# A change to a kernel

A Trainium2 kernel in Tile for eight cores. Each change is traced through the code before it is run; then its result is given, and at the end why.

## The inputs

From the reference program:

~~~python
D_MODEL = 2048
BATCH = 1
SEQ = 256
DEPTH = 2
N_A_LAYERS = DEPTH // 2
N_B_LAYERS = DEPTH - N_A_LAYERS
GDN_HEADS = 16
GDN_DK = 128
GDN_DV = 128
GDN_QK_WIDTH = GDN_HEADS * GDN_DK
GDN_V_WIDTH = GDN_HEADS * GDN_DV
GDN_CONV_CH = 2 * GDN_QK_WIDTH + GDN_V_WIDTH
GDN_PROJ = GDN_CONV_CH + GDN_V_WIDTH + 2 * GDN_HEADS
CONV_WIDTH = 4
CHUNK = 64
GDN_EPS = 1e-6
DIFF_HEADS = 16
DIFF_DK = D_MODEL // DIFF_HEADS // 2
DIFF_DV = 2 * DIFF_DK
DIFF_Q_WIDTH = 2 * DIFF_HEADS * DIFF_DK
DIFF_V_WIDTH = DIFF_HEADS * DIFF_DV
Q_BLOCK = 128
SUBLN_EPS = 1e-5
D_FF = 4 * D_MODEL
ALPHA = (2 * DEPTH) ** 0.25
BETA = (8 * DEPTH) ** -0.25
LN_EPS = 1e-5
kernel_name = "yoco_gdn_diffattn_hybrid"
_drawn_inputs = setup_float32
def setup_float32(seed: int = 0) -> dict:
    key = jax.random.key(0)
    ks = jax.random.split(key, 16)
    nrm = lambda k, shape, scale: jax.random.normal(k, shape, jnp.float32) * scale
    x = nrm(ks[0], (BATCH, SEQ, D_MODEL), 1.0)
    gdn_w_in = nrm(ks[1], (N_A_LAYERS, D_MODEL, GDN_PROJ), D_MODEL ** -0.5)
    gdn_conv_w = nrm(ks[2], (N_A_LAYERS, CONV_WIDTH, GDN_CONV_CH), CONV_WIDTH ** -0.5)
    gdn_a_log = jnp.log(jax.random.uniform(ks[3], (N_A_LAYERS, GDN_HEADS), jnp.float32, 1.0, 16.0))
    dt = jnp.exp(jax.random.uniform(ks[4], (N_A_LAYERS, GDN_HEADS), jnp.float32, math.log(1e-3), math.log(1e-1)))
    gdn_dt_bias = dt + jnp.log(-jnp.expm1(-dt))
    gdn_norm_w = 1.0 + nrm(ks[5], (N_A_LAYERS, GDN_DV), 0.02)
    gdn_w_out = nrm(ks[6], (N_A_LAYERS, GDN_V_WIDTH, D_MODEL), GDN_V_WIDTH ** -0.5 * BETA)
    diff_w_q = nrm(ks[7], (N_B_LAYERS, D_MODEL, DIFF_Q_WIDTH), D_MODEL ** -0.5)
    diff_lambda = nrm(ks[8], (N_B_LAYERS, 4, DIFF_DK), 0.1)
    diff_subln_w = 1.0 + nrm(ks[9], (N_B_LAYERS, DIFF_DV), 0.02)
    diff_w_o = nrm(ks[10], (N_B_LAYERS, DIFF_V_WIDTH, D_MODEL), DIFF_V_WIDTH ** -0.5 * BETA)
    shared_w_kv = nrm(ks[11], (D_MODEL, DIFF_Q_WIDTH + DIFF_V_WIDTH), D_MODEL ** -0.5)
    mlp_w_up = nrm(ks[12], (DEPTH, D_MODEL, D_FF), D_MODEL ** -0.5)
    mlp_w_down = nrm(ks[13], (DEPTH, D_FF, D_MODEL), D_FF ** -0.5 * BETA)
    ln_g = 1.0 + nrm(ks[14], (DEPTH, 2, D_MODEL), 0.02)
    ln_b = nrm(ks[15], (DEPTH, 2, D_MODEL), 0.02)
    return {"x": x, "gdn_w_in": gdn_w_in, "gdn_conv_w": gdn_conv_w, "gdn_a_log": gdn_a_log,
            "gdn_dt_bias": gdn_dt_bias, "gdn_norm_w": gdn_norm_w, "gdn_w_out": gdn_w_out,
            "diff_w_q": diff_w_q, "diff_lambda": diff_lambda, "diff_subln_w": diff_subln_w,
            "diff_w_o": diff_w_o, "shared_w_kv": shared_w_kv, "mlp_w_up": mlp_w_up,
            "mlp_w_down": mlp_w_down, "ln_g": ln_g, "ln_b": ln_b}
def setup_float32(seed=0):
    import zlib
    import numpy as np
    out = dict(_drawn_inputs(seed))
    spreads = {}
    factors = {'gdn_norm_w': 8.0, 'diff_subln_w': 21.499}
    for name, (base, spread) in spreads.items():
        noise = np.random.default_rng([zlib.crc32(name.encode()), seed]).standard_normal(out[name].shape)
        drawn = base * np.exp(spread * noise) if base else spread * noise
        out[name] = __import__('jax').numpy.asarray(drawn.astype(out[name].dtype))
    for name, factor in factors.items():
        out[name] = (out[name] * factor).astype(out[name].dtype)
    return out
def setup_inputs():
    return {k: jnp.asarray(v).astype(jnp.bfloat16) for k, v in setup_float32(0).items()}
~~~

## The kernel

This version passes the check below.

~~~python
import math
import ml_dtypes
import numpy as np
import concourse.bass as bass
from concourse import mybir
BF = mybir.dt.bfloat16
F32 = mybir.dt.float32
ACT = mybir.ActivationFunctionType
ALU = mybir.AluOpType
AX = mybir.AxisListType
P = 128
KT = 16
ALPHA = 4.0 ** 0.25
LN_EPS = 1e-5
GDN_EPS = 1e-6
SUBLN_EPS = 1e-5
LAMBDA_INIT = 0.8 - 0.6 * math.exp(-0.3)
ALL = ("core_a", "core_b", "hbm")
GROUPS = [list(range(8))]
def input_shard_spec():
    return {
        "gdn_w_out": (None, None, ALL),
        "diff_w_q": (None, None, ALL),
        "diff_w_o": (None, None, ALL),
        "mlp_w_up": (None, None, ALL),
        "mlp_w_down": (None, ALL, None),
        "ln_g": (None, None, ALL),
        "ln_b": (None, None, ALL),
        "gdn_a_log": (None, ALL),
        "gdn_dt_bias": (None, ALL),
    }
def _constants():
    i = np.arange(P)
    lv = np.zeros((P, 7, P), np.float32)
    for n in range(7):
        b = 1 << n
        jj, ii = i[:, None], i[None, :]
        lv[:, n, :] = (jj // (2 * b) == ii // (2 * b)) & (ii % (2 * b) >= b) & (jj % (2 * b) < b)
    triu = (i[:, None] <= i[None, :]).astype(np.float32)
    ident = np.eye(P, dtype=np.float32)
    neg = np.where(i[None, :] <= i[:, None], 0.0, -1e30).astype(np.float32)
    bf = np.concatenate([lv.reshape(P, 7 * P), triu, ident, neg], axis=1).astype(ml_dtypes.bfloat16)
    f32 = np.concatenate([triu, ident], axis=1).astype(np.float32)
    return bf, f32
def kernel(tc, ins, outs):
    nc = tc.nc
    out = outs[0]
    cbf_np, cf_np = _constants()
    cbf_d = nc.inline_tensor(cbf_np, name="cbf_table")
    cf_d = nc.inline_tensor(cf_np, name="cf_table")
    from contextlib import ExitStack
    ET = mybir.EngineType
    SYNC = mybir.DependencyInfo(mybir.DependencyClass.Sync, mybir.DependencyReason.DATA)
    with ExitStack() as st:
        const = st.enter_context(tc.sbuf_pool(name="const", bufs=1))
        wpool = st.enter_context(tc.sbuf_pool(name="w", bufs=11))
        recv = st.enter_context(tc.sbuf_pool(name="recv", bufs=1))
        pmm = st.enter_context(tc.psum_pool(name="pmm", bufs=4))
        psm = st.enter_context(tc.psum_pool(name="psm", bufs=4))
        gst = st.enter_context(ExitStack())
        gp = gst.enter_context(tc.sbuf_pool(name="gdn", bufs=1))
        def mm_tile(dt=F32, cols=512):
            return pmm.tile([P, cols], dt, name="mm")
        def sm_tile(dt=F32, cols=512):
            return psm.tile([P, cols], dt, name="sm")
        hist = []
        def load(eng, o, i, keep=8):
            ins_ = eng.dma_start(out=o, in_=i)
            if keep and len(hist) >= keep:
                tc.add_manual_dep(ins_.ins, hist[-keep].ins.name, SYNC, reason="bounded prefetch")
            hist.append(ins_)
        cbf = const.tile([P, 10 * P], BF, name="cbf")
        identt = const.tile([P, P], BF, name="identt")
        nc.scalar.dma_start(out=identt[:], in_=cbf_d[:, 8 * P:9 * P])
        ident = identt[:]
        pidv = nc.scalar.partition_id()
        xinb = wpool.tile([P, 4096], BF, name="w")
        xin = [xinb[:, h * 2048:(h + 1) * 2048] for h in range(2)]
        for h in range(2):
            for q in range(2):
                load(nc.sync, xin[h][:, q * 1024:(q + 1) * 1024], ins["x"][0, h * P:(h + 1) * P, q * 1024:(q + 1) * 1024])
        wabn = const.tile([P, KT, 32], BF, name="wabn")
        nc.sync.dma_start(out=wabn[:], in_=ins["gdn_w_in"][0][:, 8192:8224].rearrange("(k p) c -> p k c", p=P))
        pid_sp = nc.sync.partition_id()
        cwn = const.tile([4, 3, 256], BF, name="cwn")
        nc.sync.dma_start(
            out=cwn[:],
            in_=ins["gdn_conv_w"][0].rearrange("j (s c) -> j s c", s=3)[:, :, bass.ds(pid_sp * 256, 256)])
        w_in = ins["gdn_w_in"][0]
        pidd = nc.vector.partition_id()
        cf = const.tile([P, 2 * P], F32, name="cf")
        nc.gpsimd.dma_start(out=cf[:], in_=cf_d[:, :])
        alog = const.tile([P, 2], BF, name="alog")
        dtb = const.tile([P, 2], BF, name="dtb")
        nc.gpsimd.dma_start(out=alog[:], in_=ins["gdn_a_log"][0, :].partition_broadcast(P))
        nc.gpsimd.dma_start(out=dtb[:], in_=ins["gdn_dt_bias"][0, :].partition_broadcast(P))
        nw = const.tile([P, P], BF, name="nw")
        sw = const.tile([P, P], BF, name="sw")
        nc.gpsimd.dma_start(out=nw[:], in_=ins["gdn_norm_w"][0, :].partition_broadcast(P))
        nc.gpsimd.dma_start(out=sw[:], in_=ins["diff_subln_w"][0, :].partition_broadcast(P))
        lp = const.tile([P, 4, 64], BF, name="lp")
        nc.gpsimd.dma_start(
            out=lp[:].rearrange("p a b -> p (a b)"),
            in_=ins["diff_lambda"][0].rearrange("a b -> (a b)").partition_broadcast(P))
        lnn = const.tile([8, 256], BF, name="lnn")
        nc.gpsimd.dma_start(out=lnn[0:4, :], in_=ins["ln_g"].rearrange("l s c -> (l s) c"))
        nc.gpsimd.dma_start(out=lnn[4:8, :], in_=ins["ln_b"].rearrange("l s c -> (l s) c"))
        lvmask = cbf[:, 0:7 * P].rearrange("p (l c) -> p l c", l=7)
        triu_b = cbf[:, 7 * P:8 * P]
        negm = cbf[:, 9 * P:10 * P]
        triu_f = cf[:, 0:P]
        ident_f = cf[:, P:2 * P]
        ones_f = const.tile([P, P], F32, name="ones_f")
        nc.vector.memset(ones_f[:], 1.0)
        onesD = const.tile([P, 1], BF, name="onesD")
        nc.vector.memset(onesD[:], 1.0 / 2048.0)
        nhalf = const.tile([P, 4], F32, name="nhalf")
        nc.vector.memset(nhalf[:], -0.5)
        epst = const.tile([P, 2], F32, name="epst")
        nc.vector.memset(epst[:, 0:1], 0.0)
        nc.vector.memset(epst[:, 1:2], LN_EPS / 8.0)
        def load_cols(src, c0, dyn, chunks=4, kt=KT, keep=2, eng=nc.sync):
            t = wpool.tile([P, 4096], BF, name="w")
            v = t[:].rearrange("p (k c) -> p k c", k=kt)
            ncol = 4096 // kt
            s = src[:, bass.ds((pidv if eng is nc.scalar else pid_sp) * ncol + c0, ncol)] if dyn else src[:, c0:c0 + ncol]
            s = s.rearrange("(k p) c -> p k c", p=P)
            step = kt // chunks
            for i in range(chunks):
                load(eng, v[:, i * step:(i + 1) * step, :], s[:, i * step:(i + 1) * step, :], keep)
            return v
        w_k = load_cols(w_in, 2048, True, keep=8, eng=nc.scalar)
        nc.sync.dma_start(out=cbf[:], in_=cbf_d[:, :])
        w_q, w_v, w_z = [load_cols(w_in, 2048 * s, True, keep=8) for s in (0, 2, 3)]
        xown_in = const.tile([P, 2, 256], BF, name="xown_in")
        nc.sync.dma_start(
            out=xown_in[:], in_=ins["x"][0, :, bass.ds(pid_sp * 256, 256)].rearrange("(h p) c -> p h c", p=P))
        w_out = load_cols(ins["gdn_w_out"][0], 0, False)
        up = [[load_cols(ins["mlp_w_up"][0], 256 * c, False) for c in range(4)], None]
        dn = [[load_cols(ins["mlp_w_down"][0], 512 * c, False, kt=8) for c in range(4)], None]
        wkv_k = load_cols(ins["shared_w_kv"], 0, True)
        wq = load_cols(ins["diff_w_q"][0], 0, False)
        wkv_v = load_cols(ins["shared_w_kv"], 2048, True)
        wo = load_cols(ins["diff_w_o"][0], 0, False)
        up[1] = [load_cols(ins["mlp_w_up"][1], 256 * c, False) for c in range(4)]
        dn[1] = [load_cols(ins["mlp_w_down"][1], 512 * c, False, kt=8) for c in range(4)]
        names = ["o", "s1", "x1", "a1", "s2", "x2", "o2", "s3", "x3", "a2", "s4", "fin"]
        alias = {"o2": "o", "x3": "x1", "a2": "a1", "fin": "o"}
        rb = {}
        for h in range(2):
            for n in names:
                if n in alias:
                    rb[n, h] = rb[alias[n], h]
                    continue
                shp, dt = ([P, 8, 2], F32) if n[0] == "s" else ([P, 8, 260 if n[0] == "x" else 256], BF)
                rb[n, h] = recv.tile(shp, dt, name=f"r_{n}{h}")
        cc = st.enter_context(tc.collective(
            replica_groups=GROUPS, shared_outs=[rb[n, h][:] for h in range(2) for n in names if n not in alias],
            sems=len(rb)))
        sem = {key: cc.sems[i] for i, key in enumerate(rb)}
        st.enter_context(tc.manual_schedule(engines={ET.PE, ET.DVE, ET.Activation, ET.Pool}))
        def send(key, src):
            cc.remote_dma_broadcast_einops(rb[key][:], src, remote_sem=sem[key], repeat="R p f -> S p R f")
        def send_a2a(key, src):
            cc.remote_dma_broadcast_einops(rb[key][:], src, remote_sem=sem[key], rearrange="R p S f -> S p R f")
        def recvd(key):
            cc.wait_inc(sem[key], 16, acquire=[rb[key][:]])
            return rb[key]
        warm = const.tile([P, 1], F32, name="warm")
        nc.scalar.activation(warm[:], ones_f[:, 0:1], ACT.Softplus)
        xT = gp.tile([P, KT, 256], BF, name="xT")
        n = 0
        for h in range(2):
            for g in range(4):
                ps = mm_tile(BF, 1024)
                for q in range(4):
                    k = 4 * g + q
                    nc.tensor.transpose(ps[:, q * P:(q + 1) * P], xin[h][:, k * P:(k + 1) * P], ident)
                cp = nc.vector.tensor_copy if n % 2 else nc.scalar.copy
                cp(xT[:, 4 * g:4 * g + 4, h * P:(h + 1) * P], ps[:, 0:512].rearrange("p (q c) -> p q c", q=4))
                n += 1
        def flat(ap):
            return ap.rearrange("p u c -> p (u c)")
        gps = sm_tile()
        for h in range(2):
            for k in range(KT):
                nc.tensor.matmul(gps[:, 32 * h:32 * h + 32], xT[:, k, h * P:(h + 1) * P], wabn[:, k, :],
                                 start=(k == 0), stop=(k == KT - 1))
        gs = gp.tile([P, 64], F32, name="gs")
        nc.vector.tensor_copy(gs[:], gps[:, 0:64])
        g4 = [P, 2, 2]
        gv = gs[:].rearrange("p (h c) -> p h c", h=2)
        av = gp.tile(g4, F32, name="av")
        nc.vector.tensor_tensor(av[:], gv[:, :, bass.ds(pidd * 2 + 16, 2)],
                                dtb[:].unsqueeze(1).to_broadcast(g4), op=ALU.add)
        bv = gp.tile(g4, F32, name="bv")
        nc.vector.tensor_copy(bv[:], gv[:, :, bass.ds(pidd * 2, 2)])
        spl = gp.tile(g4, F32, name="spl")
        nc.scalar.activation(spl[:], av[:], ACT.Softplus)
        ea = const.tile([P, 2], F32, name="ea")
        nc.scalar.activation(ea[:], alog[:], ACT.Exp)
        g = gp.tile([P, 4], F32, name="g")
        nc.vector.scalar_tensor_tensor(g[:].rearrange("p (h c) -> p h c", h=2), spl[:], -1.0,
                                       ea[:].unsqueeze(1).to_broadcast(g4), op0=ALU.mult, op1=ALU.mult)
        grow = gp.tile([P, 4, P], F32, name="grow")
        nc.vector.tensor_copy(grow[:], g[:].unsqueeze(2).to_broadcast([P, 4, P]))
        ps = sm_tile(BF, 1024)
        for s in range(3):
            for t in range(2):
                i = 2 * s + t
                nc.tensor.transpose(ps[:, 4 * i:4 * i + 4], cwn[:, s, t * P:(t + 1) * P], ident[0:4, 0:4])
        cw = const.tile([P, 6, 4], F32, name="cw")
        nc.vector.tensor_copy(cw[:].rearrange("p a b -> p (a b)"), ps[:, 0:24])
        diag = gp.tile([P, 6, 4, P], BF, name="diag")
        def make_diag(s, eng=nc.vector):
            for t in range(2):
                for j in range(4):
                    eng.tensor_scalar(diag[:, 2 * s + t, j, :], ident, cw[:, 2 * s + t, j:j + 1], None, op0=ALU.mult)
        make_diag(1)
        make_diag(0)
        pbuf = gp.tile([P, 6, 259], BF, name="pbuf")
        nc.vector.memset(pbuf[:, :, 0:3], 0.0)
        def proj(s, w):
            ps = mm_tile()
            for t in range(2):
                for k in range(KT):
                    nc.tensor.matmul(ps[:, t * 256:(t + 1) * 256], w[:, k, t * P:(t + 1) * P], xT[:, k, :],
                                     start=(k == 0), stop=(k == KT - 1))
                    if k % 4 == 3 and k < KT - 1:
                        yield
                cp = nc.vector.tensor_copy if t else nc.scalar.copy
                cp(pbuf[:, 2 * s + t, 3:259], ps[:, t * 256:(t + 1) * 256])
                yield
        sl = {}
        def conv(s):
            ps = mm_tile()
            for hd in range(2):
                for h in range(2):
                    u = 2 * h + hd
                    for j in range(4):
                        nc.tensor.matmul(ps[:, u * P:(u + 1) * P], pbuf[:, 2 * s + hd, h * P + j:h * P + j + P],
                                         diag[:, 2 * s + hd, j, :], start=(j == 0), stop=(j == 3))
                if hd == 0:
                    yield
            th = gp.tile([P, 512], F32, name="th")
            nc.scalar.activation(th[:], ps[:], ACT.Tanh, scale=0.5)
            t = gp.tile([P, 4, P], BF, name=f"sl{s}")
            nc.vector.scalar_tensor_tensor(t[:].rearrange("p u c -> p (u c)"), th[:], 1.0, ps[:], op0=ALU.add, op1=ALU.mult)
            sl[s] = t
            yield
        def sumsq(s, scale, eps, nm):
            ss = gp.tile([P, 4], F32, name="ss" + nm)
            junk = gp.tile([P, 4, P], BF, name="junk")
            for u in range(4):
                if u % 2:
                    nc.vector.scalar_tensor_tensor(junk[:, u, :], sl[s][:, u, :], scale, sl[s][:, u, :],
                                                   op0=ALU.mult, op1=ALU.mult, accum_out=ss[:, u:u + 1])
                else:
                    nc.scalar.activation(junk[:, u, :], sl[s][:, u, :], ACT.Square, scale=scale ** 0.5, accum_out=ss[:, u:u + 1])
            r = gp.tile([P, 4], F32, name="r" + nm)
            nc.gpsimd.tensor_scalar(r[:], ss[:], eps, None, op0=ALU.add)
            nc.gpsimd.tensor_tensor(r[:], r[:], nhalf[:, 0:4], op=ALU.pow)
            return r
        def run(gen):
            for _ in gen:
                pass
        kT = gp.tile([P, 4, 2, P], BF, name="kT")
        qn = gp.tile([P, 6, P], BF, name="qn")
        qT = gp.tile([P, 6, P], BF, name="qT")
        vb = gp.tile([P, 4, P], BF, name="vb")
        kx = gp.tile([P, 4, P], BF, name="kx")
        AT = gp.tile([P, 4, P], BF, name="AT")
        rqe = gp.tile([P, 2], F32, name="rqe")
        nwh = const.tile([P, P], BF, name="nwh")
        zw = {}
        def z_gen(h):
            zps = mm_tile()
            for k in range(KT):
                nc.tensor.matmul(zps[:, 0:256], xT[:, k, h * P:(h + 1) * P], w_z[:, k, :],
                                 start=(k == 0), stop=(k == KT - 1))
                if k % 4 == 3 and k < KT - 1:
                    yield
            zt = gp.tile([P, 256], F32, name=f"zt{h}")
            nc.scalar.activation(zt[:], zps[:, 0:256], ACT.Tanh, scale=0.5)
            yield
            nc.vector.scalar_tensor_tensor(zt[:], zt[:], 1.0, zps[:, 0:256], op0=ALU.add, op1=ALU.mult)
            zw[h] = gp.tile([P, 2, P], BF, name=f"zw{h}")
            nc.vector.tensor_tensor(zw[h][:], zt[:].rearrange("p (h c) -> p h c", h=2),
                                    nwh[:].unsqueeze(1).to_broadcast([P, 2, P]), op=ALU.mult)
        def filler():
            yield from proj(0, w_q)
            yield from conv(0)
            rq = sumsq(0, float(P), P * 4 * GDN_EPS, "q")
            yield from proj(2, w_v)
            nc.vector.tensor_tensor(rqe[:], rq[:, 2:4], eg[:, 2:4], op=ALU.mult)
            for u in range(4):
                nc.vector.tensor_scalar(qn[:, u, :], sl[0][:, u, :], rq[:, u:u + 1], None, op0=ALU.mult)
            for d in range(2):
                nc.vector.tensor_scalar(qn[:, 4 + d, :], sl[0][:, 2 + d, :], rqe[:, d:d + 1], None, op0=ALU.mult)
            nc.gpsimd.tensor_scalar(nwh[:], nw[:], 0.5, None, op0=ALU.mult)
            yield from conv(2)
            tp = sm_tile(BF, 1024)
            for i in range(6):
                nc.tensor.transpose(tp[:, i * P:(i + 1) * P], qn[:, i, :], ident)
            nc.vector.tensor_copy(flat(qT[:]), tp[:, 0:768])
            yield
            for u in range(4):
                nc.vector.tensor_scalar(vb[:, u, :], sl[2][:, u, :], hb[:, u:u + 1], None, op0=ALU.mult)
            zg = z_gen(0)
            next(zg)
            yield
            at_ = sm_tile()
            for u in range(4):
                nc.tensor.matmul(at_[:, u * P:(u + 1) * P], kT[:, u, 0, :], qT[:, u, :], start=True, stop=True)
            nc.vector.tensor_tensor(flat(AT[:]), at_[:], flat(mdec[:]), op=ALU.mult)
            yield
            yield from zg
            yield from z_gen(1)
        fl = filler()
        def fill(n):
            for _ in range(n):
                next(fl, None)
        run(proj(1, w_k))
        gq = sm_tile()
        nc.tensor.matmul(gq[:, 0:4], triu_f, g[:], start=True, stop=True)
        nc.tensor.matmul(gq[:, 4:8], ones_f[:], g[:], start=True, stop=True)
        G = gp.tile([P, 8], F32, name="G")
        nc.vector.tensor_copy(G[:], gq[:, 0:8])
        gl = gp.tile([P, 4], F32, name="gl")
        nc.vector.tensor_tensor(gl[:], G[:, 4:8], G[:, 0:4], op=ALU.subtract)
        gr = sm_tile()
        for u in range(4):
            nc.tensor.matmul(gr[:, u * P:(u + 1) * P], grow[:, u, :], triu_f, start=True, stop=True)
        dec = gp.tile([P, 4, P], F32, name="dec")
        for u in range(4):
            nc.vector.tensor_scalar(dec[:, u, :], gr[:, u * P:(u + 1) * P], G[:, u:u + 1], 0.0,
                                    op0=ALU.subtract, op1=ALU.min)
        run(conv(1))
        edec = gp.tile([P, 4, P], BF, name="edec")
        nc.scalar.activation(edec[:], dec[:], ACT.Exp)
        tb = gp.tile(g4, F32, name="tb")
        nc.scalar.activation(tb[:], bv[:], ACT.Tanh, scale=0.5)
        eg = gp.tile([P, 8], F32, name="eg")
        nc.scalar.activation(eg[:, 0:4], G[:, 0:4], ACT.Exp)
        nc.scalar.activation(eg[:, 4:8], gl[:], ACT.Exp)
        fill(2)
        rk = sumsq(1, 1.0, 4 * GDN_EPS, "k")
        beta = gp.tile([P, 4], F32, name="beta")
        nc.vector.tensor_scalar(beta[:], tb[:].rearrange("p h c -> p (h c)"), 1.0, 0.5, op0=ALU.add, op1=ALU.mult)
        hb = gp.tile([P, 4], F32, name="hb")
        nc.vector.tensor_scalar(hb[:], beta[:], 0.5, None, op0=ALU.mult)
        mdec = gp.tile([P, 4, P], BF, name="mdec")
        nc.vector.tensor_tensor(mdec[:], edec[:], triu_b.unsqueeze(1).to_broadcast([P, 4, P]), op=ALU.mult)
        mdec0 = gp.tile([P, 4, P], BF, name="mdec0")
        nc.vector.tensor_tensor(mdec0[:], mdec[:], lvmask[:, 0, :].unsqueeze(1).to_broadcast([P, 4, P]), op=ALU.mult)
        fill(4)
        rkb = gp.tile([P, 4], F32, name="rkb")
        nc.vector.tensor_tensor(rkb[:], rk[:], beta[:], op=ALU.mult)
        rkx = gp.tile([P, 4], F32, name="rkx")
        kn = gp.tile([P, 4, 2, P], BF, name="kn")
        kTf = kT[:].rearrange("p u i c -> p (u i c)")
        tp = sm_tile(BF, 1024)
        ua = sm_tile()
        U = gp.tile([P, 4, P], BF, name="U")
        Ul = gp.tile([P, 7, 4, P], BF, name="Ul")
        E0 = gp.tile([P, 4, P], BF, name="E0")
        D0 = gp.tile([P, 4, P], BF, name="D0")
        for u in range(4):
            nc.vector.tensor_scalar(kn[:, u, 0, :], sl[1][:, u, :], rk[:, u:u + 1], None, op0=ALU.mult)
            nc.scalar.activation(kn[:, u, 1, :], sl[1][:, u, :], ACT.Copy, scale=rkb[:, u:u + 1])
        nc.vector.tensor_tensor(rkx[:, 0:2], rk[:, 0:2], eg[:, 4:6], op=ALU.mult)
        nc.vector.tensor_tensor(rkx[:, 2:4], rkb[:, 2:4], eg[:, 2:4], op=ALU.mult)
        for u in range(4):
            nc.gpsimd.tensor_scalar(kx[:, u, :], sl[1][:, u, :], rkx[:, u:u + 1], None, op0=ALU.mult)
        make_diag(2, nc.gpsimd)
        fill(1)
        for u in range(4):
            for i in range(2):
                nc.tensor.transpose(tp[:, (2 * u + i) * P:(2 * u + i + 1) * P], kn[:, u, i, :], ident)
        nc.scalar.copy(kTf[:, 0:512], tp[:, 0:512])
        nc.vector.tensor_copy(kTf[:, 512:1024], tp[:, 512:1024])
        fill(1)
        for u in range(4):
            nc.tensor.matmul(ua[:, u * P:(u + 1) * P], kT[:, u, 0, :], kT[:, u, 1, :], start=True, stop=True)
        def half(t, h):
            return flat(t[:, 2 * h:2 * h + 2, :])
        for h in range(2):
            nc.vector.tensor_tensor(half(Ul[:, 0], h), ua[:, 256 * h:256 * h + 256], half(mdec0, h), op=ALU.mult)
        fill(2)
        dps = sm_tile(BF, 1024)
        for u in range(4):
            nc.tensor.transpose(dps[:, u * P:(u + 1) * P], Ul[:, 0, u, :], ident)
        nc.vector.tensor_tensor(flat(U[:]), ua[:], flat(mdec[:]), op=ALU.mult)
        for h in range(2):
            nc.vector.tensor_tensor(D0[:, 2 * h:2 * h + 2, :], ident.unsqueeze(1).to_broadcast([P, 2, P]),
                                    dps[:, 256 * h:256 * h + 256].rearrange("p (u c) -> p u c", u=2), op=ALU.subtract)
            if h == 0:
                nc.vector.tensor_tensor(Ul[:, 1], U[:], lvmask[:, 1, :].unsqueeze(1).to_broadcast([P, 4, P]), op=ALU.mult)
        nc.vector.tensor_tensor(E0[:], ident.unsqueeze(1).to_broadcast([P, 4, P]), Ul[:, 0], op=ALU.subtract)
        for n in range(2, 7):
            eng = nc.vector if n < 3 else nc.gpsimd
            eng.tensor_tensor(Ul[:, n], U[:], lvmask[:, n, :].unsqueeze(1).to_broadcast([P, 4, P]), op=ALU.mult)
        E = {h: E0[:, 2 * h:2 * h + 2, :] for h in range(2)}
        D = {h: D0[:, 2 * h:2 * h + 2, :] for h in range(2)}
        def inv_level(n):
            Pm, de, ee = {}, {}, {}
            for h in range(2):
                pp = sm_tile()
                for d in range(2):
                    nc.tensor.matmul(pp[:, d * P:(d + 1) * P], Ul[:, n, 2 * h + d, :], D[h][:, d, :], start=True, stop=True)
                Pm[h] = gp.tile([P, 2, P], BF, name=f"Pm{h}")
                nc.scalar.activation(flat(Pm[h][:]), pp[:, 0:256], ACT.Copy, scale=-1.0)
            fill(1)
            for h in range(2):
                if n < 6:
                    de = sm_tile()
                    for d in range(2):
                        nc.tensor.matmul(de[:, d * P:(d + 1) * P], E[h][:, d, :], Pm[h][:, d, :], start=True, stop=True)
                    D2 = gp.tile([P, 2, P], BF, name=f"D{h}_{n % 2}")
                    nc.vector.tensor_tensor(flat(D2[:]), flat(D[h]), de[:, 0:256], op=ALU.add)
                    D[h] = D2[:]
            for h in range(2):
                ee = sm_tile()
                for d in range(2):
                    dst = ee[:, d * P:(d + 1) * P]
                    nc.tensor.matmul(dst, ident, E[h][:, d, :], start=True, stop=False)
                    nc.tensor.matmul(dst, Pm[h][:, d, :], E[h][:, d, :], start=False, stop=True)
                E2 = gp.tile([P, 2, P], BF, name=f"E{h}_{n % 2}")
                (nc.vector.tensor_copy if n == 6 and h == 0 else nc.scalar.copy)(flat(E2[:]), ee[:, 0:256])
                E[h] = E2[:]
        fill(1)
        for n in range(1, 7):
            inv_level(n)
            fill(1)
        def rms_og(pool, o_ps, zwt, eps):
            junk = pool.tile([P, P], BF, name="rjunk")
            ss = pool.tile([P, 2], F32, name="rss")
            for hd in range(2):
                nc.scalar.activation(junk[:], o_ps[:, hd * P:(hd + 1) * P], ACT.Square,
                                     scale=P ** -0.5, accum_out=ss[:, hd:hd + 1])
            r = pool.tile([P, 2], F32, name="rrr")
            nc.gpsimd.tensor_scalar(r[:], ss[:], eps, None, op0=ALU.add)
            nc.gpsimd.tensor_tensor(r[:], r[:], nhalf[:, 0:2], op=ALU.pow)
            og = pool.tile([P, 2, P], BF, name="rog")
            for hd in range(2):
                nc.vector.scalar_tensor_tensor(og[:, hd, :], o_ps[:, hd * P:(hd + 1) * P], r[:, hd:hd + 1],
                                               zwt[:, hd, :], op0=ALU.mult, op1=ALU.mult)
            return og
        def rms_T(og, payload):
            pt = sm_tile(BF, 1024)
            for hd in range(2):
                nc.tensor.transpose(pt[:, hd * P:(hd + 1) * P], og[:, hd, :], ident)
            nc.vector.tensor_copy(payload, pt[:, 0:256])
        vnA, vnB = sm_tile(), mm_tile()
        for d in range(2):
            nc.tensor.matmul(vnA[:, d * P:(d + 1) * P], E[0][:, d, :], vb[:, d, :], start=True, stop=True)
        wp = sm_tile()
        for d in range(2):
            nc.tensor.matmul(wp[:, d * P:(d + 1) * P], kx[:, 2 + d, :], E[1][:, d, :], start=True, stop=True)
        vnew = gp.tile([P, 4, P], BF, name="vnew")
        nc.vector.tensor_copy(flat(vnew[:, 0:2, :]), vnA[:, 0:256])
        nwT = gp.tile([P, 2, P], BF, name="nwT")
        nc.scalar.activation(flat(nwT[:]), wp[:, 0:256], ACT.Copy, scale=-1.0)
        fill(1)
        sps = sm_tile()
        for d in range(2):
            nc.tensor.matmul(sps[:, d * P:(d + 1) * P], kx[:, d, :], vnew[:, d, :], start=True, stop=True)
        oA = sm_tile()
        for d in range(2):
            nc.tensor.matmul(oA[:, d * P:(d + 1) * P], AT[:, d, :], vnew[:, d, :], start=True, stop=True)
        S = gp.tile([P, 2, P], BF, name="S")
        nc.scalar.copy(flat(S[:]), sps[:, 0:256])
        payA = gp.tile([P, 256], BF, name="payA")
        fill(1)
        for d in range(2):
            nc.tensor.matmul(vnB[:, d * P:(d + 1) * P], E[1][:, d, :], vb[:, 2 + d, :], start=True, stop=False)
            nc.tensor.matmul(vnB[:, d * P:(d + 1) * P], nwT[:, d, :], S[:, d, :], start=False, stop=True)
        nc.vector.tensor_copy(flat(vnew[:, 2:4, :]), vnB[:, 0:256])
        fill(2)
        oB = mm_tile()
        for d in range(2):
            dst = oB[:, d * P:(d + 1) * P]
            nc.tensor.matmul(dst, AT[:, 2 + d, :], vnew[:, 2 + d, :], start=True, stop=False)
            nc.tensor.matmul(dst, qT[:, 4 + d, :], S[:, d, :], start=False, stop=True)
        fill(3)
        rms_T(rms_og(gp, oA, zw[0], GDN_EPS), payA[:])
        send(("o", 0), payA[:])
        fill(20)
        payB = gp.tile([P, 256], BF, name="payB")
        rms_T(rms_og(gp, oB, zw[1], GDN_EPS), payB[:])
        send(("o", 1), payB[:])
        lpm = const.tile([P, 2, 64], F32, name="lpm")
        nc.gpsimd.tensor_tensor(lpm[:], lp[:, 0::2, :], lp[:, 1::2, :], op=ALU.mult)
        swl = const.tile([P, P], BF, name="swl")
        nc.gpsimd.tensor_scalar(swl[:], sw[:], 1.0 - LAMBDA_INIT, None, op0=ALU.mult)
        xo = const.tile([P, 2, 256], BF, name="xo")
        ps = sm_tile(BF, 1024)
        for h in range(2):
            for t in range(2):
                nc.tensor.transpose(ps[:, (2 * h + t) * P:(2 * h + t + 1) * P], xown_in[:, h, t * P:(t + 1) * P], ident)
        nc.vector.tensor_copy(xo[:].rearrange("p h c -> p (h c)"), ps[:, 0:512])
        ps = sm_tile(BF, 1024)
        for t in range(2):
            nc.tensor.transpose(ps[:, 8 * t:8 * t + 8], lnn[:, t * P:(t + 1) * P], ident[0:8, 0:8])
        lnp = const.tile([P, 2, 8], F32, name="lnp")
        nc.vector.tensor_copy(lnp[:].rearrange("p a b -> p (a b)"), ps[:, 0:16])
        agn = const.tile([P, 2, 4], F32, name="agn")
        nc.vector.tensor_scalar(agn[:], lnp[:, :, 0:4], ALPHA, None, op0=ALU.mult)
        pays = {}
        for i in range(3):
            for h in range(2):
                pays[i, h] = const.tile([P, 2, 130], BF, name=f"ypay{i}{h}")
                nc.gpsimd.tensor_copy(pays[i, h][:, :, 128:129], lnp[:, :, i:i + 1])
                nc.gpsimd.tensor_copy(pays[i, h][:, :, 129:130], lnp[:, :, 4 + i:5 + i])
        xog = const.tile([P, 2, 256], BF, name="xog")
        for t in range(2):
            nc.vector.tensor_scalar(xog[:, :, t * P:(t + 1) * P], xo[:, :, t * P:(t + 1) * P], agn[:, t, 0:1], None,
                                    op0=ALU.mult)
        lps = const.tile([P, 2], F32, name="lps")
        nc.vector.tensor_reduce(lps[:], lpm[:], axis=AX.X, op=ALU.add)
        lpe = const.tile([P, 2], F32, name="lpe")
        nc.scalar.activation(lpe[:], lps[:], ACT.Exp)
        neglam = const.tile([P, 1], F32, name="neglam")
        nc.vector.tensor_tensor(neglam[:], lpe[:, 1:2], lpe[:, 0:1], op=ALU.subtract)
        nc.vector.tensor_scalar(neglam[:], neglam[:], -LAMBDA_INIT, None, op0=ALU.add)
        gst.close()
        sb = st.enter_context(tc.sbuf_pool(name="sb", bufs=2))
        def ln_send(h, idx, psrc, res, resg, xkey):
            if resg is not None:
                pay = pays[idx, h]
                for t in range(2):
                    nc.vector.scalar_tensor_tensor(pay[:, t, 0:128], psrc[:, t * P:(t + 1) * P], lnp[:, t, idx:idx + 1],
                                                   resg[:, t * P:(t + 1) * P], op0=ALU.mult, op1=ALU.add)
                send((xkey, h), pay[:].rearrange("p t c -> p (t c)"))
            y = sb.tile([P, 256], BF, name="y")
            nc.vector.scalar_tensor_tensor(y[:], res, ALPHA, psrc, op0=ALU.mult, op1=ALU.add)
            y2 = sb.tile([P, 256], BF, name="y2")
            nc.scalar.activation(y2[:], y[:], ACT.Square)
            return y, y2
        def ln_part(h, idx, yy):
            sp = sm_tile()
            for c, src in enumerate(yy):
                for t in range(2):
                    nc.tensor.matmul(sp[:, c:c + 1], src[:, t * P:(t + 1) * P], onesD[:], start=(t == 0), stop=(t == 1))
            stt = sb.tile([P, 2], F32, name="stt")
            nc.vector.tensor_tensor(stt[:], sp[:, 0:2], epst[:], op=ALU.add)
            send((f"s{idx + 1}", h), stt[:])
        def ln_stats(h, idx):
            sall = recvd((f"s{idx + 1}", h))
            mv = sb.tile([P, 2], F32, name="mv")
            nc.vector.tensor_reduce(mv[:], sall[:].rearrange("p r s -> p s r"), axis=AX.X, op=ALU.add)
            nm = sb.tile([P, 1], F32, name="nm")
            nc.vector.tensor_scalar(nm[:], mv[:, 0:1], -1.0, None, op0=ALU.mult)
            var = sb.tile([P, 1], F32, name="var")
            nc.vector.scalar_tensor_tensor(var[:], mv[:, 0:1], nm[:], mv[:, 1:2], op0=ALU.mult, op1=ALU.add)
            rn = sb.tile([P, 2, P], F32, name="rn")
            r1 = sb.tile([P, 2], F32, name="r1")
            nc.gpsimd.tensor_tensor(r1[:, 0:1], var[:], nhalf[:, 0:1], op=ALU.pow)
            nc.vector.tensor_tensor(r1[:, 1:2], r1[:, 0:1], nm[:], op=ALU.mult)
            nc.vector.tensor_copy(rn[:], r1[:].unsqueeze(2).to_broadcast([P, 2, P]))
            return rn
        def ln_bcast(rn):
            bp = sm_tile()
            for c in range(2):
                nc.tensor.matmul(bp[:, c * P:(c + 1) * P], rn[:, c, :], ident_f, start=True, stop=True)
            bs = sb.tile([P, 2, P], F32, name="bs")
            nc.scalar.copy(bs[:].rearrange("p a c -> p (a c)"), bp[:, 0:256])
            return bs
        def ln_own(h, idx, bs, keep):
            q2 = sb.tile([P, 2, P], F32, name="q2")
            t1 = sb.tile([P, 2, P], F32, name="t1")
            for t in range(2):
                nc.scalar.activation(q2[:, t, :], bs[:, 1, :], ACT.Identity, scale=lnp[:, t, idx:idx + 1],
                                     bias=lnp[:, t, 4 + idx:5 + idx])
            nc.vector.tensor_tensor(t1[:], pays[idx, h][:, :, 0:128], bs[:, 0:1, :].to_broadcast([P, 2, P]), op=ALU.mult)
            xo_ = sb.tile([P, 256], BF, name=f"x{idx}own")
            nc.vector.tensor_tensor(xo_[:].rearrange("p (t c) -> p t c", t=2), t1[:], q2[:], op=ALU.add)
            xg_ = sb.tile([P, 256], BF, name=f"x{idx}ownG")
            for t in range(2):
                nc.vector.tensor_scalar(xg_[:, t * P:(t + 1) * P], xo_[:, t * P:(t + 1) * P], agn[:, t, idx + 1:idx + 2],
                                        None, op0=ALU.mult)
            keep[h] = (xo_, xg_)
        def last_ln(h, y, rn):
            bp = sm_tile()
            for c in range(2):
                nc.tensor.matmul(bp[:, c * P:(c + 1) * P], rn[:, c, :], ident_f, start=True, stop=True)
            t1 = sb.tile([P, 2, P], F32, name="t1")
            nc.vector.tensor_tensor(t1[:], y[:].rearrange("p (t c) -> p t c", t=2),
                                    bp[:, 0:P].unsqueeze(1).to_broadcast([P, 2, P]), op=ALU.mult)
            t2 = sb.tile([P, 2, P], F32, name="q2")
            nc.vector.tensor_tensor(t2[:], t1[:], bp[:, P:2 * P].unsqueeze(1).to_broadcast([P, 2, P]), op=ALU.add)
            xo_ = sb.tile([P, 256], BF, name="x3own")
            for t in range(2):
                nc.vector.tensor_scalar(xo_[:, t * P:(t + 1) * P], t2[:, t, :], lnp[:, t, 3:4], lnp[:, t, 7:8],
                                        op0=ALU.mult, op1=ALU.add)
            tp = sm_tile(BF, 1024)
            for t in range(2):
                nc.tensor.transpose(tp[:, t * P:(t + 1) * P], xo_[:, t * P:(t + 1) * P], ident)
            fp = sb.tile([P, 256], BF, name="fpay")
            nc.vector.tensor_copy(fp[:], tp[:, 0:256])
            send(("fin", h), fp[:])
            f = recvd(("fin", h))
            nc.sync.dma_start(out=out[0, h * P:(h + 1) * P, :].rearrange("p (r c) -> p r c", r=8), in_=f[:])
        coefs = {}
        def folded(h, xkey):
            xa = recvd((xkey, h))
            nrhs = 130 if h == 0 else 128
            def rhs(k):
                return xa[:, k // 2, (k % 2) * 130:(k % 2) * 130 + nrhs]
            return rhs, nrhs
        def fold_cols(h, key, ps, n):
            v = ps[:, 0:n * 130].rearrange("p (n c) -> p n c", n=n) if h == 0 else \
                ps[:, 0:n * 128].rearrange("p (n c) -> p n c", n=n)
            if h == 0:
                t = const.tile([P, n, 2], F32, name=f"cf_{key}")
                nc.scalar.copy(t[:], v[:, :, 128:130])
                coefs[key] = t
            return v[:, :, 0:128], coefs[key]
        def denorm(v, cft, n, bs, tag):
            q = sb.tile([P, n, P], BF, name="q_" + tag)
            for i in range(n):
                nc.scalar.activation(q[:, i, :], bs[:, 1, :], ACT.Identity, scale=cft[:, i, 0:1], bias=cft[:, i, 1:2])
            m1 = sb.tile([P, n, P], F32, name="m_" + tag)
            nc.vector.tensor_tensor(m1[:], v, bs[:, 0:1, :].to_broadcast([P, n, P]), op=ALU.mult)
            return m1, q
        def out_proj(h, w, okey):
            o = recvd((okey, h))
            ps = mm_tile()
            for t in range(2):
                for k in range(KT):
                    nc.tensor.matmul(ps[:, t * P:(t + 1) * P], w[:, k, t * P:(t + 1) * P],
                                     o[:, k // 2, (k % 2) * P:(k % 2 + 1) * P], start=(k == 0), stop=(k == KT - 1))
            return ps
        def mlp(h, l, idx, xkey, akey, rn, keep):
            rhs, nr = folded(h, xkey)
            hT = sb.tile([P, 8, P], BF, name="hT")
            bs = None
            for lo, hi in ((0, 3), (3, 6), (6, 8)):
                n = hi - lo
                ps = mm_tile()
                for f in range(n):
                    ft = lo + f
                    for k in range(KT):
                        nc.tensor.matmul(ps[:, f * nr:(f + 1) * nr], up[l][ft // 2][:, k, (ft % 2) * P:(ft % 2 + 1) * P],
                                         rhs(k), start=(k == 0), stop=(k == KT - 1))
                if bs is None:
                    bs = ln_bcast(rn)
                v, cft = fold_cols(h, f"up{l}{lo}", ps, n)
                m1, q = denorm(v, cft, n, bs, f"u{n}")
                nc.vector.tensor_tensor(m1[:], m1[:], q[:], op=ALU.add)
                nc.vector.scalar_tensor_tensor(hT[:, lo:hi, :], m1[:], 0.0, m1[:], op0=ALU.max, op1=ALU.mult)
                if lo == 3:
                    ln_own(h, idx, bs, keep)
                yield
            pay = sb.tile([P, 8, 256], BF, name="apay")
            for c in range(4):
                ps = mm_tile()
                for f in range(4):
                    for k in range(8):
                        nc.tensor.matmul(ps[:, f * P:(f + 1) * P], dn[l][c][:, k, f * P:(f + 1) * P], hT[:, k, :],
                                         start=(k == 0), stop=(k == 7))
                nc.scalar.copy(pay[:, 2 * c, :], ps[:, 0:256])
                nc.vector.tensor_copy(pay[:, 2 * c + 1, :], ps[:, 256:512])
                if c == 3:
                    send_a2a((akey, h), pay[:])
                yield
        def fold(h, akey):
            a = recvd((akey, h))
            ps = sm_tile()
            for r in range(8):
                nc.tensor.matmul(ps[:, 0:256], ident, a[:, r, :], start=(r == 0), stop=(r == 7))
            return ps
        kTs = const.tile([P, 2, 256], BF, name="kTs")
        vs = const.tile([P, 2, 256], BF, name="vs")
        qz = {}
        for h in range(2):
            qz[h] = const.tile([P, 2, 2, P], BF, name=f"qz{h}")
            nc.gpsimd.memset(qz[h][:], 0.0)
        def attn_proj(h, w):
            rhs, nr = frhs[h]
            ps = mm_tile()
            for t in range(2):
                for k in range(KT):
                    nc.tensor.matmul(ps[:, t * nr:(t + 1) * nr], w[:, k, t * P:(t + 1) * P], rhs(k),
                                     start=(k == 0), stop=(k == KT - 1))
            return ps
        frhs = {}
        def attn_k(h):
            frhs[h] = folded(h, "x2")
            return attn_proj(h, wkv_k)
        def attn(h, rn, psk, keep):
            def proj_T(w):
                return attn_proj(h, w)
            psq = proj_T(wq)
            bs = ln_bcast(rn)
            v, cft = fold_cols(h, "k", psk, 2)
            m1, q = denorm(v, cft, 2, bs, "u2")
            nc.vector.tensor_tensor(kTs[:, :, h * P:(h + 1) * P], m1[:], q[:], op=ALU.add)
            v, cft = fold_cols(h, "q", psq, 2)
            m1, q = denorm(v, cft, 2, bs, "u2")
            nc.vector.tensor_tensor(qz[h][0:64, :, 0, :], m1[0:64], q[0:64], op=ALU.add)
            nc.vector.tensor_tensor(qz[h][64:128, :, 1, :], m1[64:128], q[64:128], op=ALU.add)
            yield
            psv = proj_T(wkv_v)
            v, cft = fold_cols(h, "v", psv, 2)
            m1, q = denorm(v, cft, 2, bs, "u2")
            vT = sb.tile([P, 2, P], BF, name="vT")
            nc.vector.tensor_tensor(vT[:], m1[:], q[:], op=ALU.add)
            yield
            nk = (h + 1) * P
            pm = sb.tile([P, 2, 2, 256], BF, name="pm")
            mx = sb.tile([P, 4], F32, name="mx")
            sm = sb.tile([P, 4], F32, name="sms")
            nb = sb.tile([P, 4], F32, name="nb")
            ri = sb.tile([P, 2, 2], F32, name="ri")
            at = sb.tile([P, 2, 256], BF, name="at")
            t1 = sb.tile([P, 2, 256], BF, name="at1")
            sps = []
            for hd in range(2):
                ps = sm_tile()
                sps.append(ps)
                for c in range(2):
                    d = ps[:, c * 256:c * 256 + nk]
                    nc.tensor.matmul(d, qz[h][:, hd, c, :], kTs[:, hd, 0:nk], start=True, stop=False)
                    nc.tensor.matmul(ps[:, c * 256 + nk - P:c * 256 + nk], ident, negm, start=False, stop=True)
            vtp = sm_tile(BF, 1024)
            for t in range(2):
                nc.tensor.transpose(vtp[:, t * P:(t + 1) * P], vT[:, t, :], ident)
            for hd in range(2):
                ps = sps[hd]
                nc.vector.tensor_reduce(mx[:, 2 * hd:2 * hd + 2], ps[:].rearrange("p (c k) -> p c k", c=2)[:, :, 0:nk],
                                        axis=AX.X, op=ALU.max)
                nc.vector.tensor_scalar(nb[:, 2 * hd:2 * hd + 2], mx[:, 2 * hd:2 * hd + 2], -0.125, None, op0=ALU.mult)
                for c in range(2):
                    i = 2 * hd + c
                    nc.scalar.activation(pm[:, hd, c, 0:nk], ps[:, c * 256:c * 256 + nk], ACT.Exp, scale=0.125,
                                         bias=nb[:, i:i + 1], accum_out=sm[:, i:i + 1])
            for hd in range(2):
                nc.vector.reciprocal(ri[:, hd, :], sm[:, 2 * hd:2 * hd + 2])
                nc.vector.tensor_scalar(ri[:, hd, 1:2], ri[:, hd, 1:2], neglam[:], None, op0=ALU.mult)
                nc.vector.tensor_scalar(t1[:, hd, 0:nk], pm[:, hd, 1, 0:nk], ri[:, hd, 1:2], None, op0=ALU.mult)
                nc.vector.scalar_tensor_tensor(at[:, hd, 0:nk], pm[:, hd, 0, 0:nk], ri[:, hd, 0:1], t1[:, hd, 0:nk],
                                               op0=ALU.mult, op1=ALU.add)
            nc.scalar.copy(vs[:, h, :], vtp[:, 0:256])
            yield
            tp = sm_tile(BF, 1024)
            for hd in range(2):
                for b in range(h + 1):
                    nc.tensor.transpose(tp[:, (2 * hd + b) * P:(2 * hd + b + 1) * P], at[:, hd, b * P:(b + 1) * P], ident)
            aT = sb.tile([P, 2, 2, P], BF, name="aT")
            tv = tp[:, 0:512].rearrange("p (h b c) -> p h b c", h=2, b=2)
            nc.vector.tensor_copy(aT[:, :, 0:h + 1, :], tv[:, :, 0:h + 1, :])
            yield
            o_ps = sm_tile()
            for hd in range(2):
                for b in range(h + 1):
                    nc.tensor.matmul(o_ps[:, hd * P:(hd + 1) * P], aT[:, hd, b, :], vs[:, b, hd * P:(hd + 1) * P],
                                     start=(b == 0), stop=(b == h))
            og = rms_og(sb, o_ps, swl[:].unsqueeze(1).to_broadcast([P, 2, P]), SUBLN_EPS)
            yield
            pay = sb.tile([P, 256], BF, name="pay")
            rms_T(og, pay[:])
            send(("o2", h), pay[:])
            ln_own(h, 1, bs, keep)
            yield
        xr = [{}, {}, {}]
        def chain(h):
            def norm(idx, ps, res, resg, xkey):
                yy = ln_send(h, idx, ps[:, 0:256], res, resg, xkey)
                yield
                ln_part(h, idx, yy)
                yield
                return yy[0], ln_stats(h, idx)
            ps = out_proj(h, w_out, "o")
            _, rn = yield from norm(0, ps, xo[:, h, :], xog[:, h, :], "x1")
            yield
            yield from mlp(h, 0, 0, "x1", "a1", rn, xr[0])
            ps = fold(h, "a1")
            _, rn = yield from norm(1, ps, xr[0][h][0][:], xr[0][h][1][:], "x2")
            psk = attn_k(h)
            yield
            yield from attn(h, rn, psk, xr[1])
            ps = out_proj(h, wo, "o2")
            _, rn = yield from norm(2, ps, xr[1][h][0][:], xr[1][h][1][:], "x3")
            yield
            yield from mlp(h, 1, 2, "x3", "a2", rn, xr[2])
            ps = fold(h, "a2")
            y, rn = yield from norm(3, ps, xr[2][h][0][:], None, None)
            yield
            last_ln(h, y, rn)
        ch = [chain(0), chain(1)]
        order = (
            "a b a b a a b aa aaaa"
            "b a b a a b a a a bb a a b a b"
            "a b a b a a b a b a b b aa b b a b a"
            "b a b a b b a b a b bbbb"
        )
        for c in order.replace(" ", ""):
            next(ch["ab".index(c)], None)
        for c in ch:
            for _ in c:
                pass
~~~

## The check

Each version is built for the chip and then run in the instruction-level simulator with its race detector on. The run must end, and the outputs must be finite and agree with the reference within bounds. A version can fail by a data race, a semaphore race, a deadlock, NaN or inf, wrong values, a read of memory that it has not written, or a refusal by the build. The simulator fills memory that was never written with NaN and refuses most reads of bytes that still belong to an earlier tile. Tile gives a tile its slot at its first write; tiles of one tag take their slots in the order in which the code first writes them, while other ready work may be reordered; a deadlock over slots is found when the kernel is built.

## Change 1, to the kernel above

~~~diff
--- before.py
+++ after.py
@@ -258,8 +258,7 @@
                 else:
                     nc.scalar.activation(junk[:, u, :], sl[s][:, u, :], ACT.Square, scale=scale ** 0.5, accum_out=ss[:, u:u + 1])
             r = gp.tile([P, 4], F32, name="r" + nm)
-            nc.gpsimd.tensor_scalar(r[:], ss[:], eps, None, op0=ALU.add)
-            nc.gpsimd.tensor_tensor(r[:], r[:], nhalf[:, 0:4], op=ALU.pow)
+            nc.gpsimd.tensor_scalar(r[:], ss[:], eps, -0.5, op0=ALU.add, op1=ALU.pow)
             return r
         def run(gen):
             for _ in gen:
~~~

### Trace

1. The diff has one hunk, in `sumsq`.
   - Removed: the GpSimd `tensor_scalar` that added `eps`, and the GpSimd `tensor_tensor` that raised `r` to the power `nhalf[:, 0:4]` in place.
   - Added: one GpSimd `tensor_scalar` on `ss[:]` with scalars `eps` and -0.5, `op0=ALU.add`, `op1=ALU.pow`.
   - Touched: `ss` and `r`, both F32 [128, 4] in SBUF, and one read of `nhalf`. No PSUM bank, semaphore, tag or shape changes.

2. Do the two forms compute the same function? The removed pair gives `r = ss + eps`, then `r = r ** nhalf`. `nc.vector.memset(nhalf[:], -0.5)` fills all four columns, so the old result is `(ss + eps) ** -0.5`. In the new form the first scalar goes with `op0` and the second with `op1`. The `beta` line fixes that order: `tensor_scalar(beta[:], tb..., 1.0, 0.5, op0=ALU.add, op1=ALU.mult)` is half of (tanh + 1). The new result is therefore `(ss + eps) ** -0.5`, with the base on the left, as in the removed `tensor_tensor`. Reversed operands would need a flag that the line does not carry.

3. Numbers for the two calls. `sumsq(1, 1.0, 4 * GDN_EPS, "k")` gives eps = 4e-6. `sumsq(0, float(P), P * 4 * GDN_EPS, "q")` gives eps = 128 * 4e-6 = 5.12e-4. Can the base be negative or zero? For u = 0 and 2 the Square activation accumulates squares. For u = 1 and 3 the accumulator takes `scale * sl * sl`. Each column is at least 0, so the base is at least 4e-6 and the power at most 500. No NaN or inf arises. The only numeric change is that the F32 intermediate is no longer stored to `r`. If anything is kept differently inside the instruction, it is of F32 rounding size, far below the bf16 `kn` and `qn`.

4. Who writes the new operand? `ss` columns 0 and 2 come from ScalarE, and columns 1 and 3 from VectorE, through `accum_out=ss[:, u:u + 1]`. All four are written before the new line in the trace, exactly the bytes the removed add read. Tile derives the cross-engine waits from these accesses, and manual scheduling keeps the code's order on Pool. No unwritten byte is read.

5. Who reads `r`? For "k": `rkb`, `rkx` and `kn[:, u, 0, :]`. For "q": `rqe` and the `qn` scalings. Each used to depend on the in-place power and now depends on the single instruction. No reader can see the intermediate sum, because it no longer exists in memory. The removed read-after-write between two Pool instructions stayed on the same partitions. The tags "rk" and "rq" and their one slot each are unchanged.

6. Does removing the `nhalf[:, 0:4]` read strand anything? `nhalf` is still read by `rms_og` as `nhalf[:, 0:2]` and by `ln_stats` as `nhalf[:, 0:1]`, after the memset. Its tile remains live and nothing waits specifically on the removed instruction.

7. Is the instruction legal on Pool? `ss` and `r` are F32 in SBUF, so the rule that GpSimd cannot touch PSUM is satisfied. Two immediates need no matching pointer dtype. GpSimd `tensor_scalar` is already issued with a single operation, and VectorE uses it with two. `ALU.pow` appears only in GpSimd `tensor_tensor`. The Trainium skill does not say whether GpSimd's `tensor_scalar` accepts pow as second operation. The existence of the `nhalf` tile is a reason for caution: it could reflect a restriction on scalar pow or merely a choice. The printed lines do not settle this, so the point stays open.

8. Neighbours on Pool. For "q" the filler next issues `nwh` on Pool; for "k", `kx` and `make_diag(2, nc.gpsimd)` follow. None of these reads `r` directly; `kx` uses `rkx`, which VectorE computes from `rk` and `rkb`. That chain still orders it. The collective sends come much later, so one fewer Pool instruction removes no ordering they use.

9. Weighing. Values, finiteness, ordering and slots all hold by steps 2 to 6. The riskiest new access is the Pool read of `ss` under two operations, and its data is closed by the `accum_out=ss[:, u:u + 1]` lines. The one remaining fault that could come first is a build refusal of pow in a GpSimd `tensor_scalar`; no printed line establishes it. The forecast is a pass, with that refusal as the main alternative.

Verdict before the run: it passes the check (chance of passing: 57 in 100).

### Result

The version was refused by the build.

~~~text
AssertionError: tensor_scalar on nc.gpsimd: op0=add and op1=pow must each be one of bypass, add, subtract, mult, max, min, is_equal, is_gt, is_ge, is_le, is_lt, the Pool engine's TENSOR_SCALAR op set (neuron-cc: NCC_IXCG966 "Instruction engine check failed (Pool)"; a bit-vector op pair is a Vector-engine-only form there, NCC_IBIR766). not_equal and the bit-vector ops run on nc.vector.tensor_scalar; divide, pow, mod and abs_max on neither engine's tensor_scalar
~~~

## Trying a fix

Step 7 left this open; the refusal confirms it: `op0=add and op1=pow` in the new GpSimd `tensor_scalar`, with pow outside Pool's set and on neither engine's `tensor_scalar`. A repair must take pow from `tensor_tensor` and still leave Pool one instruction; VectorE can add `eps`.

~~~diff
--- before.py
+++ after.py
@@ -259,5 +259,6 @@
                     nc.scalar.activation(junk[:, u, :], sl[s][:, u, :], ACT.Square, scale=scale ** 0.5, accum_out=ss[:, u:u + 1])
             r = gp.tile([P, 4], F32, name="r" + nm)
-            nc.gpsimd.tensor_scalar(r[:], ss[:], eps, -0.5, op0=ALU.add, op1=ALU.pow)
+            nc.vector.tensor_scalar(r[:], ss[:], eps, None, op0=ALU.add)
+            nc.gpsimd.tensor_tensor(r[:], r[:], nhalf[:, 0:4], op=ALU.pow)
             return r
         def run(gen):
~~~

The refused form is gone: pow runs in a GpSimd `tensor_tensor`, as in `rms_og`, and VectorE gets a plain add on F32 in SBUF. Pool keeps one instruction per `sumsq` call. The new risk is the handover of `r` from VectorE to Pool, which Tile orders; the squares on ScalarE wait for nothing after the add, so no cycle arises. No tile or slot is added and the values stay, so a pass is expected. Chance of passing: 96 in 100.

The patched version passed the check.

The run confirms that the refusal is gone and that the VectorE add feeding a Pool `tensor_tensor` power passes; the patched version was not run on a chip. The patch cures the fault for the check. It gives up the fusion and the dropped `nhalf` read, but keeps one Pool instruction per call. "must take pow from `tensor_tensor`" is too strong: a `Sqrt` ACTIVATE with `nc.vector.reciprocal` is another way to the -0.5 power, not tried here.

## Why change 1 failed

Both operations of a Pool `tensor_scalar` must belong to the set that the engine has for that instruction form. The rule comes from the build's message: addition is in the set, the power is not. Before the change the removed pair respected it, since the `tensor_scalar` only added `eps` and the power was a `tensor_tensor` against a tile of -0.5.

On a chip. The build refuses this version, so no program exists and nothing reaches a chip.

The trace in hindsight. Step 7 stopped short. It found the exact place and noted that pow "appears only in GpSimd `tensor_tensor`", then left the point open, and step 9 forecast a pass with the refusal as the alternative. Single operations on GpSimd and two operations on VectorE say nothing about pow.

The printed code gave evidence rather than proof: `sumsq`, `rms_og` and `ln_stats` all raise to -0.5 through a `tensor_tensor` against `nhalf`, a constant tile that serves nothing else. In `sumsq` and `rms_og` it follows a `tensor_scalar` add with a free second scalar. Three such detours are a strong hint that the scalar form is not available, and should have moved the forecast to a refusal.

Step 8's remark that none of the neighbours reads `r` directly holds. Steps 2 to 6 argue from arithmetic, ordering and slots, but they describe an instruction that the build refuses.

To carry over. When a change writes or alters a Pool `tensor_scalar`, check each of its operations against the set the engine allows for that instruction form. By the build's message, moving the power to VectorE's `tensor_scalar` would not help either. A constant tile kept only to feed one operation through `tensor_tensor` is evidence that the scalar form may be refused.
